# A change to a kernel

A Trainium2 kernel in raw Bass. Each change is traced through the code before it is run; then its result is given, and at the end why.

## The inputs

From the reference program:

~~~python
D_MODEL = 1024
BATCH = 1
SEQ = 1024
DEPTH = 1
DEC_BATCH = 8
DEC_SEQ = 8
PAST_LEN = 1024
PAGE_SIZE = 128
N_META = 16
HEAD_DIM = 64
N_HEADS_A = 8
N_HEADS_B = 8
N_IDX_HEADS = 8
IDX_DIM = 64
TOP_K_MAX = 256
Q_BLOCK = 128
ROPE_THETA = 10000.0
D_FF = 2816
CONV_W = 3
RMS_EPS = 1e-6
WIDTH_A = N_HEADS_A * HEAD_DIM
WIDTH_B = N_HEADS_B * HEAD_DIM
SPLIT_SIZES = (WIDTH_A, WIDTH_A, WIDTH_A, N_IDX_HEADS * IDX_DIM, IDX_DIM, N_IDX_HEADS,
               WIDTH_B, WIDTH_B, WIDTH_B, D_MODEL, D_MODEL)
IN_WIDTH = sum(SPLIT_SIZES)
kernel_name = 'hybrid_dsa_stickbreaking_convffn_step'
_drawn_inputs = setup_inputs
def setup_inputs(seed: int = 0) -> dict:
    key = jax.random.key(seed)
    ks = jax.random.split(key, 24)
    n_pages = PAST_LEN // PAGE_SIZE
    n_phys = (DEC_BATCH * n_pages * 5) // 4
    nrm = lambda k, shape, scale: jax.random.normal(k, shape, jnp.float32) * scale
    page_table = jax.random.permutation(ks[8], n_phys)[:DEC_BATCH * n_pages]
    page_table = page_table.reshape(DEC_BATCH, n_pages).astype(jnp.int32)
    return {
        'x_prompt': nrm(ks[0], (BATCH, SEQ, D_MODEL), 1.0),
        'x_sample': nrm(ks[1], (DEC_BATCH, DEC_SEQ, D_MODEL), 1.0),
        'cache_k_a': nrm(ks[2], (DEPTH, n_phys, PAGE_SIZE, N_HEADS_A, HEAD_DIM), 1.0),
        'cache_v_a': nrm(ks[3], (DEPTH, n_phys, PAGE_SIZE, N_HEADS_A, HEAD_DIM), 1.0),
        'cache_k_idx': nrm(ks[4], (DEPTH, n_phys, PAGE_SIZE, IDX_DIM), 1.0),
        'cache_k_b': nrm(ks[5], (DEPTH, n_phys, PAGE_SIZE, N_HEADS_B, HEAD_DIM), 1.0),
        'cache_v_b': nrm(ks[6], (DEPTH, n_phys, PAGE_SIZE, N_HEADS_B, HEAD_DIM), 1.0),
        'state_conv': nrm(ks[7], (DEPTH, DEC_BATCH, CONV_W - 1, D_FF), 1.0),
        'page_table': page_table,
        'meta_tokens': nrm(ks[9], (N_META, D_MODEL), 1.0),
        'g_attn': 1.0 + nrm(ks[10], (DEPTH, D_MODEL), 0.02),
        'w_in': nrm(ks[11], (DEPTH, D_MODEL, IN_WIDTH), D_MODEL ** -0.5),
        'w_branch_a': nrm(ks[12], (DEPTH, WIDTH_A, D_MODEL), WIDTH_A ** -0.5),
        'w_branch_b': nrm(ks[13], (DEPTH, WIDTH_B, D_MODEL), WIDTH_B ** -0.5),
        'w_o': nrm(ks[14], (DEPTH, D_MODEL, D_MODEL), D_MODEL ** -0.5),
        'g_ffn': 1.0 + nrm(ks[15], (DEPTH, D_MODEL), 0.02),
        'w_up': nrm(ks[16], (DEPTH, D_MODEL, 2 * D_FF), D_MODEL ** -0.5),
        'conv_w': nrm(ks[17], (DEPTH, CONV_W, D_FF), CONV_W ** -0.5),
        'conv_b': nrm(ks[18], (DEPTH, D_FF), 0.02),
        'w_down': nrm(ks[19], (DEPTH, D_FF, D_MODEL), D_FF ** -0.5),
        'g_final': 1.0 + nrm(ks[20], (D_MODEL,), 0.02),
    }
def setup_inputs(seed=0):
    import zlib
    import numpy as np
    out = dict(_drawn_inputs(seed))
    spreads = {}
    factors = {'g_attn': 2.88, 'g_ffn': 2.851, 'conv_b': 5.402, 'g_final': 2.923}
    for name, (base, spread) in spreads.items():
        noise = np.random.default_rng([zlib.crc32(name.encode()), seed]).standard_normal(out[name].shape)
        drawn = base * np.exp(spread * noise) if base else spread * noise
        out[name] = jnp.asarray(drawn.astype(out[name].dtype))
    for name, factor in factors.items():
        out[name] = (out[name] * factor).astype(out[name].dtype)
    return out
~~~

## The kernel

This version passes the check below. Parts that the changes do not touch are left out, as marked.

~~~python
from contextlib import ExitStack, contextmanager
import numpy as np
import concourse.bass as bass
import concourse.mybir as mybir
F32 = mybir.dt.float32
F32R = mybir.dt.float32r
BF16 = mybir.dt.bfloat16
I32 = mybir.dt.int32
ALU = mybir.AluOpType
ACT = mybir.ActivationFunctionType
AX = mybir.AxisListType
P = 128
# ... lines 13 to 22 left out
HD = 64
# ... lines 24 to 29 left out
NT = (NP_ROWS + P - 1) // P
ROWS = NT * P
# ... lines 32 to 45 left out
    def __init__(self, sem, n=0):
        self.sem, self.n = sem, n
# ... lines 48 to 55 left out
    at, places = 0, {}
# ... lines 57 to 62 left out
def norm_transpose(nc, ctx, tag, load_rows, x_all, sums, gamma, ident, hi, lo, load_constants, constants_in, prefetch):
    def sb(name, shape, dt=F32):
        return ctx.enter_context(nc.sbuf_tensor(f"{tag}_{name}", shape, dt))
    def sem(name):
        return nc.alloc_semaphore(f"{tag}_{name}")
# ... lines 68 to 75 left out
    turned = [ctx.enter_context(nc.psum_tensor(f"{tag}_turned{i}", [P, KC, P], F32)) for i in range(2)]
# ... lines 77 to 82 left out
    with nc.Block() as block:
        @block.sync
        def _(sp):
            for t in range(NT):
                sp.dma_start(x_all[:, t, :], load_rows[t]).then_inc(rows_in[t], 16)
                if t == 1:
                    sp.dma_start(gain[:], gamma.to_broadcast([P, D])).then_inc(gain_in, 16)
# ... lines 90 to 93 left out
        def _(act):
# ... lines 95 to 108 left out
            for t in range(NT):
                for g, (first, _) in enumerate(GROUPS):
                    if t + 1 == first:
# ... lines 112 to 117 left out
        def _(dve):
# ... lines 119 to 135 left out
            for t in range(NT + 1):
                for g, (first, _) in enumerate(GROUPS):
                    if t == first:
# ... lines 139 to 165 left out
def projections(nc, ctx, tag, w_in, cos, sin, hi, lo, w_raw, raw_in, done, proj, head, plain_pairs, behind, selection, load_ahead, load_between=None):
    def sb(name, shape, dt=F32):
        return ctx.enter_context(nc.sbuf_tensor(f"{tag}_{name}", shape, dt))
    def sem(name):
        return nc.alloc_semaphore(f"{tag}_{name}")
# ... lines 171 to 179 left out
    acc = [ctx.enter_context(nc.psum_tensor(f"{tag}_acc{s}", [P, 512], F32)) for s in range(RING)]
# ... lines 181 to 204 left out
    with nc.Block() as block:
# ... lines 206 to 259 left out
        def _(dve):
# ... lines 261 to 270 left out
            def rotary(k, v, t, width, turned):
                b = v % 2
                n = turned // HD
                half = HD // 2
                x = acc[v % RING][:, 0:turned].rearrange("p (h d) -> p h d", d=HD)
                halves = acc[v % RING][:, 0:turned].rearrange("p (h d) -> p h d", d=half)
                a = with_cos[b][:, 0:turned].rearrange("p (h d) -> p h d", d=half)
# ... lines 278 to 285 left out
                c_t = cos_sb[:, t, None, :].to_broadcast([P, 2 * n, half])
                dve.tensor_tensor(a, halves, c_t, ALU.mult)
                for to, fro in ((0, half), (half, 0)):
                    s_t = sin_sb[:, t, None, to:to + half].to_broadcast([P, n, half])
                    ins = dve.tensor_tensor(z[:, :, to:to + half], x[:, :, fro:fro + half], s_t, ALU.mult)
# ... lines 291 to 332 left out
    def __init__(self, sem, per, unit=1):
        self.sem, self.per, self.unit = sem, per, unit
# ... lines 335 to 362 left out
        at = (2 * u + s) * PAGES + j
# ... lines 364 to 366 left out
class PromptRows:
    def __init__(self, nc, ctx, proj):
        def sb(name, shape):
            return ctx.enter_context(nc.sbuf_tensor(f"pi_{name}", shape, F32))
# ... lines 371 to 381 left out
def sample_index(nc, ctx, proj, loads, rows, sel16, later, ident, scores_out):
    def sb(name, shape, dt=F32):
        return ctx.enter_context(nc.sbuf_tensor(f"si_{name}", shape, dt))
    def sem(name):
        return nc.alloc_semaphore(f"si_{name}")
# ... lines 387 to 396 left out
    turned = [ctx.enter_context(nc.psum_tensor(f"si_turned{i}", [P, 512], F32)) for i in range(3)]
    dots = [ctx.enter_context(nc.psum_tensor(f"si_dots{i}", [P, 512], F32)) for i in range(NC)]
    sums = [ctx.enter_context(nc.psum_tensor(f"si_sums{i}", [2 * NQ, 512], F32)) for i in range(2)]
    rows_in, weights_in, padded, stored = sem("rows_in"), sem("weights_in"), sem("padded"), sem("stored")
    weights_set, turns, turned_out, dotted, relued, summed, sums_out = (
        sem(x) for x in ("weights_set", "turns", "turned_out", "dotted", "relued", "summed", "sums_out"))
# ... lines 403 to 405 left out
    def half(s):
        return slice(s * HQ, (s + 1) * HQ)
    with nc.Block() as block:
# ... lines 409 to 429 left out
        def _(pe):
# ... lines 431 to 443 left out
            def dot(u):
                pe.wait_ge(turned_out, u + 1)
                for c, (a, n) in enumerate(CH):
                    if u:
                        pe.wait_ge(relued, NC * (u - 1) + c + 1)
                    for s in range(2):
                        ins = pe.matmul(dots[c][half(s), 0:n], q_t[u % 2][half(s), :], keys_t[u % 2][half(s), a:a + n],
# ... lines 451 to 516 left out
FULL_T = 2
INDEX_TILES = list(range(FULL_T, NT))
SCORE_AT, SCORES_W = packed(INDEX_TILES)
def prompt_index(nc, ctx, rows, sample_scores, ident, scores):
    def sb(name, shape, dt=F32):
        return ctx.enter_context(nc.sbuf_tensor(f"pi_{name}", shape, dt))
    def sem(name):
        return nc.alloc_semaphore(f"pi_{name}")
# ... lines 525 to 534 left out
    turned = [ctx.enter_context(nc.psum_tensor(f"pi_turned{i}", [P, 4, P], F32)) for i in range(2)]
    dots = [ctx.enter_context(nc.psum_tensor(f"pi_dots{i}", [P, 512], F32)) for i in range(RING)]
# ... lines 537 to 626 left out
class Bisection:
# ... lines 628 to 631 left out
    def __init__(self, nc, ctx, scores):
        n = len(INDEX_TILES)
        self.flags = ctx.enter_context(nc.sbuf_tensor("bi_flags", [P, SCORES_W], BF16))
        def sb(name, dt=F32):
            return ctx.enter_context(nc.sbuf_tensor(f"bi_{name}", [P, n], dt))
# ... lines 637 to 667 left out
    def part(self, dve, i, n, parts, bits):
        steps, tiles = self.steps, len(INDEX_TILES)
        for x in range(n * bits * tiles // parts, (n + 1) * bits * tiles // parts):
            b, j = divmod(x, tiles)
# ... lines 672 to 690 left out
class Selection:
# ... lines 692 to 694 left out
    def __init__(self, nc, ctx, search, spare):
# ... lines 696 to 698 left out
        self.low_half, self.high_half, self.carry = (
            ctx.enter_context(nc.sbuf_tensor(f"tk_{n}", [P, len(INDEX_TILES)], I32))
            for n in ("low_half", "high_half", "carry"))
        self.halves, self.ended, self.causal = (nc.alloc_semaphore(f"tk_{n}") for n in ("halves", "ended", "causal"))
    def place_first(self, nc, ctx):
        self.first = ctx.enter_context(nc.sbuf_tensor("tk_first", [P, FULL_T, FULL_T * P], BF16))
    def of_tile(self, t):
        if t < FULL_T:
            return self.first[:, t, 0:key_width(t)]
# ... lines 708 to 713 left out
            at = self.of_tile(t)[:, t * P:(t + 1) * P]
            ins = pool.affine_select(out=at, in_=at, compare_op=ALU.is_ge, fill=NEG, base=0,
                                     pattern=[[-1, P]], channel_multiplier=1).then_inc(self.causal, 1)
        pool.wait_ge(self.causal, 2 * FULL_T)
    def next_threshold(self, dve):
        search, thr = self.search, self.search.thr
        mag, cand, low_half, high_half = search.mag[:], search.cand[:], self.low_half[:], self.high_half[:]
        halves = self.halves
        dve.wait_ge(search.steps.sem, search.steps.at(search.TURNS - 1, search.STEPS * search.LAST - 1))
        dve.tensor_scalar(low_half, mag, 0xFFFF, None, ALU.bitwise_and)
        dve.tensor_scalar(high_half, mag, 0x7FFF0000, None, ALU.bitwise_and).then_inc(halves, 1)
        dve.wait_ge(halves, 1)
        dve.tensor_tensor(low_half, low_half, search.one[:], ALU.add).then_inc(halves, 1)
        dve.wait_ge(halves, 2)
        dve.tensor_scalar(self.carry[:], low_half, 0x10000, None, ALU.bitwise_and).then_inc(halves, 1)
        dve.wait_ge(halves, 3)
        dve.tensor_scalar(low_half, low_half, 0xFFFF, None, ALU.bitwise_and)
        dve.tensor_tensor(high_half, high_half, self.carry[:], ALU.add).then_inc(halves, 1)
        dve.wait_ge(halves, 4)
        dve.tensor_tensor(cand, high_half, low_half, ALU.bitwise_or).then_inc(self.ended, 1)
        dve.wait_ge(self.ended, 1)
        dve.tensor_tensor(thr[:], search.cand[:].bitcast(F32), search.sign[:], ALU.mult).then_inc(self.ended, 1)
        dve.wait_ge(self.ended, 2)
    def count_not_above(self, dve, j):
        ins = self.search.count_tile(dve, j, ALU.is_le)
        if j == len(INDEX_TILES) - 1:
            ins.then_inc(self.ended, 1)
    def choose(self, dve, j, step):
        ended, n = self.ended, 3 + self.PER * j + step
        search, t = self.search, INDEX_TILES[j]
        w = key_width(t)
        eq, rk, need = self.equal[:, 0:w], self.rank[:, 0:w], search.need[:, j:j + 1]
        dve.wait_ge(ended, n)
        if step == 0:
            dve.tensor_scalar(need, search.count[:, j:j + 1], BIG, BIG * (TOPK - w), ALU.mult, ALU.add).then_inc(ended, 1)
        elif step == 1:
            dve.tensor_scalar(eq, search.of_tile(j), search.thr[:, j:j + 1], BIG, ALU.is_equal, ALU.mult).then_inc(ended, 1)
        elif step == 2:
            dve.tensor_tensor_scan(rk, eq, eq, 0.0, ALU.add, ALU.bypass).then_inc(ended, 1)
        elif step == 3:
            dve.scalar_tensor_tensor(rk, rk, need, eq, ALU.is_le, ALU.mult).then_inc(ended, 1)
        else:
            dve.scalar_tensor_tensor(self.of_tile(t), search.flags_of(j), -BIG, rk, ALU.mult, ALU.add).then_inc(ended, 1)
    def part(self, dve, n, parts):
        tiles = len(INDEX_TILES)
        for x in range(n * self.PARTS // parts, (n + 1) * self.PARTS // parts):
            if x == 0:
                self.next_threshold(dve)
            if x < tiles:
                self.count_not_above(dve, x)
            else:
                self.choose(dve, *divmod(x - tiles, self.PER))
    def store(self, sp, sample_mask, stored):
        sp.dma_start(sample_mask, self.of_tile(NT - 1)[S_AT:P, 0:SK]).then_inc(stored, 16)
EXP_LN_SET = 6
def load_exp_ln(nc, act):
    act.add_instruction(mybir.InstLoadActFuncSet(name=nc.get_next_instruction_name(), engine=act.engine,
                                                 act_func_set_id=EXP_LN_SET))
def stick(nc, ctx, proj, ident, q_rows, k_rows, qk_in, selection, sample_mask, load_ahead, out_t):
    def sb(name, shape, dt=F32):
        return ctx.enter_context(nc.sbuf_tensor(f"st_{name}", shape, dt))
    def sem(name):
        return nc.alloc_semaphore(f"st_{name}")
    NS, NTB, R, TURN_LAG, USE_LAG = 4, 2, 4, 3, 4
    NG = PAIRS * NT
    QK = [("q", 0, 4), ("k", 0, 4), ("q", 4, 4), ("k", 4, 4), ("both", 8, 1)]
    QK_WITH = {6: (0, 1), 7: (2, 3), 8: (4,)}
    TURNS = [(g, hh, k0, min(4, g % NT + 1 - k0)) for g in range(NG) for hh in range(2) for k0 in range(0, g % NT + 1, 4)]
    jobs, scores_of, copies_of = 0, [], {}
    for b in range(len(QK)):
        copies_of[0, b] = jobs
        jobs += 1
    for g in range(NG):
        i, t = divmod(g, NT)
        scores_of.append([])
        for a, w in chunks(key_width(t)):
            for hh in range(2):
                scores_of[g].append((jobs, hh, a, w))
                jobs += 1
        for b in QK_WITH.get(t, ()) if i + 1 < PAIRS else ():
# ... lines 794 to 800 stand in the diff
    k_t = [sb(f"k_t{b}", [P, ROWS]) for b in range(2)]
    prob = [[sb(f"prob{b}_{hh}", [P, NP_ROWS]) for hh in range(2)] for b in range(R)]
    rest = [[sb(f"rest{b}_{hh}", [P, NP_ROWS]) for hh in range(2)] for b in range(R)]
    prob_t = [[sb(f"prob_t{b}_{hh}", [P, NT, P]) for hh in range(2)] for b in range(2)]
    o_all = [sb(f"o_all{b}", [P, ROWS]) for b in range(2)]
    forbidden, spread_one = sb("forbidden", [P, P], BF16), sb("spread_one", [P, P], BF16)
# ... lines 807 to 812 stand in the diff
    made, taken, scanned, weighed, turns, turns_out, used, o_out = (
        sem(x) for x in ("made", "taken", "scanned", "weighed", "turns", "turns_out", "used", "o_out"))
    tiled = proj.rearrange("(t p) n -> p t n", p=P)
    def half(hh):
        return slice(hh * HD, (hh + 1) * HD)
    with nc.Block() as block:
        @block.sync
        def _(sp):
            def load_qk(i):
                sp.dma_start(q_rows, tiled[:, :, O_QB + P * i:O_QB + P * (i + 1)]).then_inc(qk_in, 16)
                sp.dma_start(k_rows, tiled[:, :, O_KB + P * i:O_KB + P * (i + 1)]).then_inc(qk_in, 16)
            selection.store(sp, sample_mask, mask_stored)
            load_ahead(sp)
            for i in range(PAIRS):
                if i >= 2:
                    sp.wait_ge(used, (i - 1) * NT)
                sp.dma_start(v_rows[i % 2][:], tiled[:, :, O_VB + P * i:O_VB + P * (i + 1)]).then_inc(v_in[i % 2], 16)
                if i + 1 < PAIRS:
                    sp.wait_ge(made, copies_of[i, len(QK) - 1] + 1)
                    load_qk(i + 1)
                if i >= 1:
                    sp.wait_ge(o_out, i * len(O_GROUPS))
                    sp.dma_start(out_t[i - 1, :, 0:NP_ROWS], o_all[(i - 1) % 2][:, 0:NP_ROWS]).then_inc(stored[(i - 1) % 2], 16)
            sp.wait_ge(mask_stored, 16)
            sp.wait_ge(o_out, PAIRS * len(O_GROUPS))
            sp.dma_start(out_t[PAIRS - 1, :, 0:NP_ROWS], o_all[(PAIRS - 1) % 2][:, 0:NP_ROWS]
                         ).then_inc(stored[(PAIRS - 1) % 2], 16)
            for b in range(2):
                sp.wait_ge(stored[b], 16 * PAIRS // 2)
        @block.gpsimd
        def _(pool):
            pool.memset(forbidden[:], 0.0).then_inc(mask_made, 1)
            pool.wait_ge(mask_made, 1)
            pool.affine_select(out=forbidden[:], in_=forbidden[:], compare_op=ALU.is_gt, fill=NEG, base=0,
                               pattern=[[-1, P]], channel_multiplier=1).then_inc(mask_made, 1)
            pool.tensor_copy(spread_one[:], ident[:]).then_inc(mask_made, 1)
            selection.allow_all(pool)
            for g in range(NG):
                r, w = tile_rows(g % NT), key_width(g % NT)
                for hh in range(2):
                    pool.wait_ge(scanned, 2 * g + hh + 1)
                    x = prob[g % R][hh][0:r, 0:w - 1]
                    pool.tensor_tensor(x, x, rest[g % R][hh][0:r, 1:w], ALU.mult).then_inc(weighed, 1)
        @block.tensor
        def _(pe):
            def turn_qk(i, b):
                what, t0, n = QK[b]
                c = copies_of[i, b]
                if b == 0:
                    pe.wait_ge(qk_in, 32 * (i + 1))
                if c >= NS:
                    pe.wait_ge(taken, c - NS + 1)
                for t in range(t0, t0 + n):
                    for k, rows in enumerate([q_rows, k_rows] if what == "both" else [q_rows if what == "q" else k_rows]):
                        at = (t - t0 + k) * P
                        ins = pe.transpose(banks[c % NS][:, at:at + P], rows[:, t, :], ident[:])
                ins.then_inc(made, 1)
            def score(g):
                i, t = divmod(g, NT)
                r = tile_rows(t)
                if t == 0:
                    pe.wait_ge(taken, copies_of[i, len(QK) - 1] + 1)
                last = scores_of[g][-2][0]
                for c, hh, a, w in scores_of[g]:
                    if hh == 0:
                        pe.wait_ge(taken, c + 1 - NS + 1)
                    ins = pe.matmul(banks[c % NS][:, 0:w], q_t[i % 2][half(hh), t * P:(t + 1) * P],
                                    k_t[i % 2][half(hh), a:a + w], start=True, stop=True)
                    if c < last:
                        ins.then_inc(made, 1)
                for c, hh, a, w in scores_of[g][-2:]:
                    at = slice(t * P - a, t * P - a + r)
                    pe.matmul(banks[c % NS][0:r, at], spread_one[0:r, 0:r], forbidden[0:r, 0:r], start=False, stop=True,
                              skip_group_check=True).then_inc(made, 1)
            def turn(g):
                r = tile_rows(g % NT)
                for c in turns_of[g]:
                    hh, k0, n = TURNS[c][1:]
                    pe.wait_ge(weighed, 2 * g + hh + 1)
                    if c >= NTB:
                        pe.wait_ge(turns_out, c - NTB + 1)
                    for j in range(n):
                        kt = k0 + j
                        w = tile_rows(kt)
                        ins = pe.transpose(turned[c % NTB][0:w, j, 0:r], prob[g % R][hh][0:r, kt * P:kt * P + w],
                                           ident[0:r, 0:r])
                    ins.then_inc(turns, 1)
            def use(g):
                i, t = divmod(g, NT)
                r = tile_rows(t)
                if t == 0:
                    pe.wait_ge(v_in[i % 2], 16 * (i // 2 + 1))
                pe.wait_ge(turns_out, turns_of[g][-1] + 1)
                b = i * len(O_GROUPS) + group_of[t]
                first, last = O_GROUPS[group_of[t]]
                at = (t - first) * P
                if t == first and b >= 2:
                    pe.wait_ge(o_out, b - 1)
                for kt in range(t + 1):
                    w = tile_rows(kt)
                    for hh in range(2):
                        ins = pe.matmul(o[b % 2][half(hh), at:at + r], v_rows[i % 2][0:w, kt, half(hh)],
                                        prob_t[g % 2][hh][0:w, kt, 0:r], start=kt == 0, stop=kt == t,
                                        skip_group_check=True)
                ins.then_inc(used, 1)
            for b in range(len(QK)):
                turn_qk(0, b)
            pe.wait_ge(mask_made, 3)
            for n in range(NG + USE_LAG):
                if n < NG:
                    score(n)
                    i, t = divmod(n, NT)
                    for b in QK_WITH.get(t, ()) if i + 1 < PAIRS else ():
                        turn_qk(i + 1, b)
                if n >= USE_LAG:
                    use(n - USE_LAG)
                if TURN_LAG <= n < NG + TURN_LAG:
                    turn(n - TURN_LAG)
        @block.scalar
        def _(act):
            def take_qk(i, b):
                what, t0, n = QK[b]
                c = copies_of[i, b]
                act.wait_ge(made, c + 1)
                if b == 0 and i >= 2:
                    act.wait_ge(made, scores_of[(i - 1) * NT - 1][-1][0] + 1)
                at = slice(t0 * P, (t0 + n) * P)
                if what in ("q", "both"):
                    ins = act.activation(q_t[i % 2][:, at], banks[c % NS][:, 0:n * P], ACT.Copy, scale=HD ** -0.5)
                if what in ("k", "both"):
                    from_k = P if what == "both" else 0
                    ins = act.activation(k_t[i % 2][:, at], banks[c % NS][:, from_k:from_k + n * P], ACT.Copy)
                ins.then_inc(taken, 1)
            def open_tile(g):
                r = tile_rows(g % NT)
                if g >= R:
                    act.wait_ge(weighed, 2 * (g - R + 1))
                    act.wait_ge(turns, turns_of[g - R][-1] + 1)
                for c, hh, a, w in scores_of[g]:
                    act.wait_ge(made, c + 1)
                    act.activation(rest[g % R][hh][0:r, a:a + w], banks[c % NS][0:r, 0:w], ACT.Sigmoid, scale=-1.0)
                    act.activation(prob[g % R][hh][0:r, a:a + w], banks[c % NS][0:r, 0:w], ACT.Sigmoid).then_inc(taken, 1)
            def take_turns(g):
                r = tile_rows(g % NT)
                if g >= 2:
                    act.wait_ge(used, g - 1)
                for c in turns_of[g]:
                    hh, k0, n = TURNS[c][1:]
                    w = tile_rows(k0)
                    act.wait_ge(turns, c + 1)
                    act.activation(prob_t[g % 2][hh][0:w, k0:k0 + n, 0:r], turned[c % NTB][0:w, 0:n, 0:r],
                                   ACT.Copy).then_inc(turns_out, 1)
            for b in range(len(QK)):
                take_qk(0, b)
            for n in range(NG + TURN_LAG):
                if n < NG:
                    open_tile(n)
                    i, t = divmod(n, NT)
                    for b in QK_WITH.get(t, ()) if i + 1 < PAIRS else ():
                        take_qk(i + 1, b)
                if n >= TURN_LAG:
                    take_turns(n - TURN_LAG)
        @block.vector
        def _(dve):
            def evacuate(i, k):
                first, last = O_GROUPS[k]
                b = i * len(O_GROUPS) + k
                dve.wait_ge(used, i * NT + last)
                if k == 0 and i >= 2:
# ... lines 982 to 994 stand in the diff
                    if t + 1 == O_GROUPS[group_of[t]][1]:
                        evacuate(i, group_of[t])
def sparse(nc, ctx, proj, ident, q_rows, k_rows, rows_in, selection, out_t, loads):
    def sb(name, shape, dt=F32):
        return ctx.enter_context(nc.sbuf_tensor(f"sp_{name}", shape, dt))
    def sem(name):
        return nc.alloc_semaphore(f"sp_{name}")
    NS, NTB, R = 4, 2, 3
    DOTS = [(t, c, a, w, hh) for t in range(NT) for c, (a, w) in enumerate(chunks(key_width(t))) for hh in range(2)]
    TURNS = [(t, hh, k0, min(4, t + 1 - k0)) for t in range(NT) for hh in range(2) for k0 in range(0, t + 1, 4)]
    dots_of = [[c for c, d in enumerate(DOTS) if d[0] == t] for t in range(NT)]
    turns_of = [[c for c, d in enumerate(TURNS) if d[0] == t] for t in range(NT)]
    assert NT % R == 0
    v_rows = sb("v_rows", [P, NT, P])
    q_t, k_t = sb("q_t", [P, ROWS]), sb("k_t", [P, ROWS])
    prob = [[sb(f"prob{b}_{hh}", [P, NP_ROWS]) for hh in range(2)] for b in range(R)]
    prob_t = [[sb(f"prob_t{b}_{hh}", [P, NT, P]) for hh in range(2)] for b in range(2)]
    top = [sb(f"top{b}", [P, 2, 4]) for b in range(R)]
    low = [sb(f"low{b}", [P, 2]) for b in range(R)]
    total = [sb(f"total{b}", [P, 2]) for b in range(R)]
    part = [sb(f"part{b}", [P, 2]) for b in range(R)]
    o_all = sb("o_all", [P, ROWS])
    dots = [ctx.enter_context(nc.psum_tensor(f"sp_dots{b}", [P, 512], F32)) for b in range(NS)]
    turned = [ctx.enter_context(nc.psum_tensor(f"sp_turned{b}", [P, 4, P], F32)) for b in range(NTB)]
    o = [ctx.enter_context(nc.psum_tensor(f"sp_o{b}", [P, P], F32)) for b in range(2)]
    v_in = sem("v_in")
    qk_turned = Steps(sem("qk_turned"), 5)
    qk_out = Steps(sem("qk_out"), 5)
    dotted = Steps(sem("dotted"), len(DOTS))
    masked = Steps(sem("masked"), len(DOTS))
    lowest = Steps(sem("lowest"), NT)
    powered = Steps(sem("powered"), 2 * NT)
    parted = Steps(sem("parted"), NT)
    shared = Steps(sem("shared"), 2 * NT)
    turns = Steps(sem("turns"), len(TURNS))
    turns_out = Steps(sem("turns_out"), len(TURNS))
    used = Steps(sem("used"), NT)
    o_out = Steps(sem("o_out"), NT)
    stored = Steps(sem("stored"), 1, 16)
    tiled = proj.rearrange("(t p) n -> p t n", p=P)
    QK = [("q", 0, 4), ("k", 0, 4), ("q", 4, 4), ("k", 4, 4), ("both", 8, 1)]
    def half(hh):
        return slice(hh * HD, (hh + 1) * HD)
    with nc.Block() as block:
        @block.sync
        def _(sp):
            stored.credit(sp)
            def load_rows(i):
                sp.dma_start(q_rows[:], tiled[:, :, bass.ds(O_QA + P * i, P)]).then_inc(rows_in, 16)
                sp.dma_start(k_rows[:], tiled[:, :, bass.ds(O_KA + P * i, P)]).then_inc(rows_in, 16)
            def body(i, last):
                sp.wait_ge(used.sem, used.at(i, -1))
                sp.dma_start(v_rows[:], tiled[:, :, bass.ds(O_VA + P * i, P)]).then_inc(v_in, 16)
                if not last:
                    sp.wait_ge(qk_turned.sem, qk_turned.at(i, 4))
                    load_rows(i + 1)
                load_ahead(i)
                sp.wait_ge(o_out.sem, o_out.at(i, NT - 1))
                sp.dma_start(out_t[bass.ds(i, 1), :, 0:NP_ROWS].rearrange("a p n -> p (a n)"),
                             o_all[:, 0:NP_ROWS]).then_inc(stored.sem, 16)
            def load_ahead(i):
                if i == 0:
                    sp.wait_ge(loads.numbers_in, 16)
                    numbers.extend(loads.page_numbers(sp, h) for h in range(2))
                    loads.load_rows(sp, loads.A)
                    loads.load_rows(sp, loads.B)
                    loads.load_masks(sp)
                if i < 3:
                    loads.load_keys(sp, i, numbers[i % 2])
                if i >= 1:
                    loads.load_values(sp, i - 1, numbers[(i - 1) % 2])
            numbers = []
            loads.load_numbers(sp)
            for i in range(PAIRS):
                body(i, i == PAIRS - 1)
            sp.wait_ge(stored.sem, stored.at(PAIRS - 1, 0))
        @block.tensor
        def _(pe):
            for x in (qk_turned, dotted, turns, used):
                x.credit(pe)
            banks = [x[:] for x in dots] + [turned[0][:].rearrange("p a n -> p (a n)")]
            def score(i, t):
                for c in dots_of[t]:
                    a, w, hh = DOTS[c][2:]
                    if hh == 0:
                        pe.wait_ge(qk_out.sem, qk_out.at(i, 4 if t == 0 else max(2 * (t // 4) + (t < NT - 1), 4 * (a > 0))))
                        pe.wait_ge(masked.sem, masked.at(i, last_user(c + 1, NS, len(DOTS))))
                    pe.matmul(dots[c % NS][:, 0:w], q_t[half(hh), t * P:(t + 1) * P], k_t[half(hh), a:a + w],
                              start=True, stop=True).then_inc(dotted.sem, 1)
            def turn(i, t):
                r = tile_rows(t)
                for c in turns_of[t]:
                    hh, k0, n = TURNS[c][1:]
                    wait_apart(pe, (shared, i, 2 * t + hh), (turns_out, i, last_user(c, NTB, len(TURNS))))
                    for j in range(n):
                        kt = k0 + j
                        w = tile_rows(kt)
                        ins = pe.transpose(turned[c % NTB][0:w, j, 0:r], prob[t % R][hh][0:r, kt * P:kt * P + w],
                                           ident[0:r, 0:r])
                    ins.then_inc(turns.sem, 1)
            def use(i, t):
                r = tile_rows(t)
                pe.wait_ge(turns_out.sem, turns_out.at(i, turns_of[t][-1]))
                pe.wait_ge(o_out.sem, o_out.at(i, last_user(t, 2, NT)))
                for kt in range(t + 1):
                    w = tile_rows(kt)
                    for hh in range(2):
                        ins = pe.matmul(o[t % 2][half(hh), 0:r], v_rows[0:w, kt, half(hh)],
                                        prob_t[t % 2][hh][0:w, kt, 0:r], start=kt == 0, stop=kt == t)
# ... lines 1104 to 1160 left out
        def _(dve):
            for x in (masked, lowest, parted, shared, o_out):
                x.credit(dve)
            with dve.Fori(0, PAIRS) as i:
                def evacuate(t):
                    dve.wait_ge(used.sem, used.at(i, t))
                    if t == 0:
                        dve.wait_ge(stored.sem, stored.at(i, -1))
                    r = tile_rows(t)
                    dve.tensor_copy(o_all[:, t * P:t * P + r], o[t % 2][:, 0:r]).then_inc(o_out.sem, 1)
                for n in range(NT + 1):
# ... lines 1172 to 1197 left out
                    if n >= 4:
                        evacuate(n - 4)
                for t in range(NT + 1 - 4, NT):
                    evacuate(t)
class SampleLoads:
# ... lines 1203 to 1209 left out
    def __init__(self, nc, ctx, proj, caches, pages, sample_mask):
        def sb(name, shape, dt=F32):
            return ctx.enter_context(nc.sbuf_tensor(f"sa_{name}", shape, dt, side="right"))
        def sem(name):
            return nc.alloc_semaphore(f"sa_{name}")
# ... lines 1215 to 1257 left out
def sample_attn(nc, ctx, loads, own2, spread, mine, strict, forbid, ident, out_ts, next_weights, next_place, next_in):
    def sb(name, shape, dt=F32):
        return ctx.enter_context(nc.sbuf_tensor(f"sa_{name}", shape, dt))
    def sem(name):
        return nc.alloc_semaphore(f"sa_{name}")
# ... lines 1263 to 1280 left out
    z = [ctx.enter_context(nc.psum_tensor(f"sa_z{b}", [P, 3, 512], F32)) for b in range(2)]
    turned = [ctx.enter_context(nc.psum_tensor(f"sa_turned{k}", [P, 512], F32)) for k in range(2)]
# ... lines 1283 to 1303 left out
    with nc.Block() as block:
# ... lines 1305 to 1333 left out
        def _(pool):
# ... lines 1335 to 1340 left out
            for b in range(2):
                for i in range(NB // 2):
                    ins = pool.tensor_tensor(q_wide[b][:, i, :, :], q_rows[b][:, i:i + 1, :].to_broadcast([P, 2, HD]),
                                             own2[:, :, None].to_broadcast([P, 2, HD]), ALU.mult)
                ins.then_inc(widened, 1)
            for u in range(NU):
# ... lines 1347 to 1350 left out
                pool.tensor_tensor(prob_new[:], prob[b][:, None, PAST:SK].to_broadcast([P, NB, NQ]),
                                   mine[:, u // 2, :, None].to_broadcast([P, NB, NQ]), ALU.mult).then_inc(new_spread, 1)
# ... lines 1353 to 1541 left out
        def _(dve):
# ... lines 1543 to 1572 left out
            def sum_from_end(u):
                n = 3 * (u // 2)
                dve.wait_ge(softened, n + 2)
                dve.tensor_tensor_scan(least[:, ::-1], soft[:, ::-1], soft[:, ::-1], 0.0, ALU.add,
                                       ALU.bypass).then_inc(softened, 1)
# ... lines 1578 to 1585 left out
            def keep_own(u):
# ... lines 1587 to 1590 left out
                mask = own2[:, :, None].to_broadcast([P, 2, HD])
# ... lines 1592 to 1625 left out
def merge(nc, ctx, proj, out_ts, w_in, hi, lo, x_all, ident, w_o, w_o_in):
    def sb(name, shape, dt=F32):
        return ctx.enter_context(nc.sbuf_tensor(f"me_{name}", shape, dt))
    def sem(name):
        return nc.alloc_semaphore(f"me_{name}")
# ... lines 1631 to 1634 left out
    acc = [ctx.enter_context(nc.psum_tensor(f"me_acc{b}", [P, 2, 512], F32)) for b in range(2)]
    turned = ctx.enter_context(nc.psum_tensor("me_turned", [P, KC, P], F32))
# ... lines 1637 to 1644 left out
    with nc.Block() as block:
# ... lines 1646 to 1677 left out
        def _(pe):
# ... lines 1679 to 1685 left out
            for t in range(NT):
                pe.wait_ge(o_lo_made, t + 1)
                for b in range(2):
                    if t:
                        pe.wait_ge(gated, 2 * (t - 1) + b + 1)
                    for c in range(PAIRS):
# ... lines 1692 to 1694 left out
                        for half in range(2):
                            at = slice(half * 512, (half + 1) * 512)
                            out = acc[b][:, half, :]
# ... lines 1698 to 1759 left out
def output_norm(nc, ctx, load_rows, w_in, gamma, ident, hi, lo, x_all, load_up):
    def sb(name, shape, dt=F32):
        return ctx.enter_context(nc.sbuf_tensor(f"wo_{name}", shape, dt))
    def sem(name):
        return nc.alloc_semaphore(f"wo_{name}")
# ... lines 1765 to 1769 left out
    acc = [ctx.enter_context(nc.psum_tensor(f"wo_acc{b}", [P, 2, 512], F32)) for b in range(RING)]
    turned = ctx.enter_context(nc.psum_tensor("wo_turned", [P, KC, P], F32))
# ... lines 1772 to 1781 left out
    with nc.Block() as block:
        @block.sync
        def _(sp):
            sp.dma_start(gain[:], gamma.to_broadcast([P, D])).then_inc(gain_in, 16)
# ... lines 1786 to 1812 left out
        def _(pe):
# ... lines 1814 to 1820 left out
            for t in range(NT):
# ... lines 1822 to 1824 left out
                for c in range(KC):
                    if t == 0:
                        pe.wait_ge(lo_made, c + 1)
                    for half in range(2):
                        n = slice(half * 512, (half + 1) * 512)
                        out = acc[t % RING][:, half, :]
# ... lines 1831 to 1877 left out
def ffn(nc, ctx, up_raw, up_in, load_up, w_down, conv_w, conv_b, state, hi, lo, x_all, sums, conv_out):
    def sb(name, shape, dt=F32):
        return ctx.enter_context(nc.sbuf_tensor(f"ff_{name}", shape, dt))
    def sem(name):
        return nc.alloc_semaphore(f"ff_{name}")
    NG, W = 3, PACKED // 3
# ... lines 1884 to 1898 left out
    up = [ctx.enter_context(nc.psum_tensor(f"ff_up{b}", [P, W], F32)) for b in range(UP_RING)]
    down = [ctx.enter_context(nc.psum_tensor(f"ff_down{b}", [P, 512], F32)) for b in range(DOWN_RING)]
# ... lines 1901 to 1921 left out
    with nc.Block() as block:
        @block.sync
        def _(sp):
# ... lines 1925 to 1930 left out
            def body(k, parity, first, last):
# ... lines 1932 to 1934 left out
                if not first:
# ... lines 1936 to 1946 left out
        def _(pe):
            def product(k, parity):
                pe.wait_ge(up_lo_made, k + 1)
                for u in range(2 * NG):
                    half, group = u // NG, u % NG
# ... lines 1952 to 1955 left out
                    for c in range(KC):
                        w, w_rest = up_hi[parity][:, half, c, :], up_lo[parity][:, half, c, :]
# ... lines 1958 to 1961 left out
            def product_down(k, parity):
                pe.wait_ge(g_lo_made, k + 1)
                pe.wait_ge(down_lo_made, k + 1)
                for v in range(ND):
                    t, half = v // 2, v % 2
                    n = (ND * parity + v) % DOWN_RING
                    pe.wait_ge(down_added.sem, down_added.at(k, v - DOWN_RING))
                    at, cols = slice(t * P, (t + 1) * P), slice(half * 512, (half + 1) * 512)
# ... lines 1970 to 1972 left out
            def body(k, parity, first, last):
                product(k, parity)
                if not first:
# ... lines 1976 to 1979 left out
        def _(act):
# ... lines 1981 to 1995 left out
            def body(k, parity, first, last):
# ... lines 1997 to 2008 left out
                if not first:
# ... lines 2010 to 2030 left out
        def _(dve):
# ... lines 2032 to 2049 left out
            def add_down(k, parity):
                for v in range(ND):
                    t, half = v // 2, v % 2
                    n = (ND * parity + v) % DOWN_RING
                    dve.wait_ge(down_done, ND * k + v + 1)
                    at = x_all[:, t, half * 512:(half + 1) * 512]
                    dve.wait_ge(down_added.sem, down_added.at(k, v - ND))
                    dve.tensor_tensor(at, at, down[n][:], ALU.add).then_inc(down_added.sem, 1)
            def body(k, parity, first, last):
                if not first:
# ... lines 2060 to 2062 left out
                if not first:
# ... lines 2064 to 2071 left out
                if not first:
# ... lines 2073 to 2088 left out
                if not first:
# ... lines 2090 to 2094 left out
def norm_out(nc, ctx, x_all, sums, gain, y):
    def sb(name, shape, dt=F32):
        return ctx.enter_context(nc.sbuf_tensor(f"no_{name}", shape, dt))
    def sem(name):
        return nc.alloc_semaphore(f"no_{name}")
# ... lines 2100 to 2104 left out
    with nc.Block() as block:
        @block.sync
        def _(sp):
            sp.dma_start(gain_sb[:], gain.to_broadcast([P, D])).then_inc(gain_in, 16)
# ... lines 2109 to 2132 left out
def program(nc, a, y, proj, conv_out):
# ... lines 2134 to 2138 left out
    with ExitStack() as whole:
# ... lines 2140 to 2202 left out
        with nc.cleanup_on_exit():
            with ExitStack() as scope:
# ... lines 2205 to 2210 left out
                with ExitStack() as wide:
# ... lines 2212 to 2217 left out
                    def load_up(sp, k):
                        for half in range(2):
                            sp.dma_start(up_raw[:, half, :, :],
                                         up_cols[:, :, bass.ds(half * DFF + k * P, P)]).then_inc(up_in, 16)
# ... lines 2222 to 2247 left out
    before = np.arange(NQ)[None] < query[:, None]
# ... lines 2249 to 2291 left out
~~~

## The check

Each version is built for the chip and then run in the instruction-level simulator with its race detector on. The run must end, and the outputs must be finite and agree with the reference within bounds. A version can fail by a data race, a semaphore race, a deadlock, NaN or inf, wrong values, a read of memory that it has not written, or a refusal by the build. The simulator fills memory that was never written with NaN and refuses most reads of bytes that still belong to an earlier tile.

## Change 1, to the kernel above

~~~diff
--- before.py
+++ after.py
@@ -794,7 +794,7 @@
             copies_of[i + 1, b] = jobs
             jobs += 1
     turns_of = [[c for c, d in enumerate(TURNS) if d[0] == g] for g in range(NG)]
-    O_GROUPS = [(0, 4), (4, 8), (8, NT)]
+    O_GROUPS = [(0, 3), (3, 6), (6, NT)]
     group_of = [next(k for k, (a, b) in enumerate(O_GROUPS) if a <= t < b) for t in range(NT)]
     v_rows = [sb(f"v_rows{b}", [P, NT, P]) for b in range(2)]
     q_t = [sb(f"q_t{b}", [P, ROWS]) for b in range(2)]
@@ -807,6 +807,8 @@
     banks = [ctx.enter_context(nc.psum_tensor(f"st_banks{b}", [P, 512], F32)) for b in range(NS)]
     turned = [ctx.enter_context(nc.psum_tensor(f"st_turned{b}", [P, 4, P], F32)) for b in range(NTB)]
     o = [ctx.enter_context(nc.psum_tensor(f"st_o{b}", [P, 4 * P], F32)) for b in range(2)]
+    unused = o[0][:, 3 * P:3 * P + 1]
+    unused_set = sem("unused_set")
     mask_made, mask_stored = sem("mask_made"), sem("mask_stored")
     v_in = [sem(f"v_in{b}") for b in range(2)]
     stored = [sem(f"stored{b}") for b in range(2)]
@@ -982,13 +984,15 @@
                     dve.wait_ge(stored[i % 2], 16 * (i // 2))
                 w = min(last * P, NP_ROWS) - first * P
                 dve.tensor_copy(o_all[i % 2][:, first * P:first * P + w], o[b % 2][:, 0:w]).then_inc(o_out, 1)
+            dve.memset(unused, 1.0).then_inc(unused_set, 1)
+            dve.wait_ge(unused_set, 1)
             for n in range(NG + USE_LAG + 1):
                 if n < NG:
                     r, w = tile_rows(n % NT), key_width(n % NT)
                     for hh in range(2):
                         dve.wait_ge(taken, max(c for c, h2, _, _ in scores_of[n] if h2 == hh) + 1)
                         x = rest[n % R][hh][0:r, 0:w]
-                        dve.tensor_tensor_scan(x[:, ::-1], x[:, ::-1], x[:, ::-1], 1.0, ALU.mult,
+                        dve.tensor_tensor_scan(x[:, ::-1], x[:, ::-1], unused[0:r, :].to_broadcast([r, w]), 1.0, ALU.mult,
                                                ALU.bypass).then_inc(scanned, 1)
                 if n >= USE_LAG + 1:
                     i, t = divmod(n - USE_LAG - 1, NT)
~~~

### Trace

1. The diff, hunk by hunk.
 - `O_GROUPS` changes from 4, 4 and 1 tiles to 3, 3 and 3. It feeds `group_of`, the column `at` in `use`, the `o_out` waits and `evacuate`.
 - `unused = o[0][:, 3 * P:3 * P + 1]` names column 384 of PSUM tensor `st_o0`. Semaphore `unused_set` is new.
 - VectorE gains a memset of that column and a wait on it.
 - The scan's second data operand changes from `x[:, ::-1]` in SBUF to `unused[0:r, :].to_broadcast([r, w])` in PSUM.

2. Groups, by hand. In `use`, `at = (t - first) * P` gives 0, 128, 256 for t = 0, 1, 2, for 3, 4, 5 and for 6, 7, 8. The highest column written is 383. `evacuate` copies `w` = 384, 384 and `min(1152, NP_ROWS) - 768`, at most 384. The destination starts at 0, 384 and 768 in `o_all`. Column 384 of `o[0]` is therefore touched by no matmul and no copy, and the three ranges still tile the row.

3. Do the `o_out` counts still agree? There are still three groups per pair, so `i * len(O_GROUPS)` is unchanged. Group b = 2 begins at g = 6 and waits `o_out >= 1`. PE reaches `use(6)` at n = 10. VectorE evacuates group 0 at n - 5 = 2, so n = 7, after scans that need only scores up to tile 7, already issued by PE. Group b = 3 begins at g = 9 (PE n = 13) and waits for 2; group 1 (t = 5) is evacuated at n = 10. The last group, b = 3*PAIRS - 1, ends at t = 8 and is evacuated on the last trip, n = NG + 4. No cycle arises.

4. Is column 384 written before it is read? `dve.memset(unused, 1.0).then_inc(unused_set, 1)` followed by `dve.wait_ge(unused_set, 1)` precedes every scan on the same queue. The memset covers all P partitions and is fp32, legal for a PSUM write. PE `use(0)` cannot be running then, since it needs `turns_out`, which needs `weighed`, which needs `scanned` from the first scans. Initialisation is closed.

5. Operand legality and value. The scan has one SBUF tensor and one PSUM tensor; the Trainium skill's PSUM page allows VectorE at most one tensor input from PSUM, so this form fits. `ALU.bypass` as the second operation leaves the second operand out of the result, so the running product stays the same. A `start` matmul clears status bits of the bank, not data, so column 384 keeps 1.0.

6. Who else uses the bank of `o[0]` while a scan reads it? `o[b]` is `[P, 4 * P]` F32, 2048 bytes per partition, one whole bank. The scan now reads that bank for all `w` elements on partitions 0 to r-1. PE writes it in `use(g)` for every even b: `pe.matmul(o[b % 2][half(hh), at:at + r], ...)`, on partitions 0-63 and 64-127. Same bank, same quadrants, different columns.

7. Is there an order between them? Take g = 0. At PE n = 4: `score(4)`, then `use(0)`, which waits for `v_in[0] >= 16` and `turns_out` past the turns of tile 0, then writes `o[0]`. VectorE at n = 4 waits only for `taken` of the scores of tile 4, then runs two scans reading `o[0]`. `taken` orders the scan after ScalarE's sigmoids, which follow `score(4)`. Nothing makes the scan wait for `used >= 1`, and nothing makes `use(0)` wait for `scanned` of tile 4. Its chain reaches only the scan of tile 0. The two may overlap.

8. A middle trip: `use(1)` at PE n = 5 and `use(2)` at n = 6 also write `o[0]`, while scans of tiles 5 and 6 read it. The only `used` wait on VectorE is inside `evacuate`, reached first at n = 7 for `used >= 3`. The scans at 4, 5 and 6 stand before it. At pair 1, b = 4 is even and tiles 12 to 14 repeat the pattern. Before the change the scan touched SBUF only, and `evacuate` read `o[b % 2]` under `used`, with `o_out` guarding reuse. The new read has no such pair of waits.

9. Does disjoint addressing save it? The PSUM page states that TensorE writing and VectorE reading one bank and quadrant together is a collision even at disjoint columns, and that the guard must be by bank. The scans are long streams, recurring every trip beside several matmuls, so overlap is very likely.

10. Weighing: grouping, counts, initialisation and values hold. The fault met first is the PSUM bank conflict between the scans' reads of `o[0]` and `use`'s writes, from about tiles 1 to 4 onward. The forecast is a data race report.

Verdict before the run: it fails with a data race (chance of passing: 6 in 100).

### Result

The version failed with a data race.

~~~text
PsumBankConflict: PSUM bank conflict (core 0): PE WRITE(st_o0) and the earlier DVE READ(st_o0) both use PSUM bank 6, partitions 0-31, and nothing orders them: the earlier instruction is DVE instruction #731 and engine PE is only synchronized with DVE instructions through #725.
Prior Instruction I-8252 : DVE TensorScalarPtr wait:S[st_taken]>=13 out=[dt.float32@st_rest3_1_set+511:[[1040, 128], [-1, 512]]] in=[dt.float32@st_rest3_1_set+511:[[1040, 128], [-1, 512]], 1, dt.float32@st_o0_set+384:[[512, 128], [0, 512]]] op0=AluOpType.mult reverse0=False op1=AluOpType.bypass reverse1=False apply_transpose=False is_tensor_scalar_addr=False is_scalar_tensor_tensor=True is_tensor_tensor_scan=True negate_second_output=False  update:S[st_scanned]++1
Current Instruction I-6186 :  PE Matmult wait:S[st_turns_out]>=2 out=[dt.float32@st_o0_set:[[512, 64], [1, 128]]] in=[dt.float32@st_prob_t0_0_set:[[1152, 128], [1, 128]], dt.float32@st_v_rows0_set:[[1152, 128], [1, 64]]] start_tensor_calc=True stop_tensor_calc=True tile_size=(128, 64) tile_position=(0, 0) 
~~~

## Trying a fix

Steps 6 to 9 found this: PE I-6186, which waits for `st_turns_out` >= 2, is the matmul of `use(0)` into `st_o0`. DVE #731, I-8252, is a scan reading `st_o0_set+384`, and PE is synchronized only through #725. A repair must give the column a bank that PE never writes; `NS` = 3 frees one of eight.

~~~diff
--- before.py
+++ after.py
@@ -775,5 +775,5 @@
     def sem(name):
         return nc.alloc_semaphore(f"st_{name}")
-    NS, NTB, R, TURN_LAG, USE_LAG = 4, 2, 4, 3, 4
+    NS, NTB, R, TURN_LAG, USE_LAG = 3, 2, 4, 3, 4
     NG = PAIRS * NT
     QK = [("q", 0, 4), ("k", 0, 4), ("q", 4, 4), ("k", 4, 4), ("both", 8, 1)]
@@ -808,5 +808,6 @@
     turned = [ctx.enter_context(nc.psum_tensor(f"st_turned{b}", [P, 4, P], F32)) for b in range(NTB)]
     o = [ctx.enter_context(nc.psum_tensor(f"st_o{b}", [P, 4 * P], F32)) for b in range(2)]
-    unused = o[0][:, 3 * P:3 * P + 1]
+    idle = ctx.enter_context(nc.psum_tensor("st_idle", [P, 512], F32))
+    unused = idle[:, 0:1]
     unused_set = sem("unused_set")
     mask_made, mask_stored = sem("mask_made"), sem("mask_stored")
~~~

The scans now share no bank with PE or ScalarE, and the PSUM total stays at 3 + 2 + 2 + 1 = 8 banks. The new risk is the shorter score ring. Its waits all use `NS`: before the pair c, c + 1, PE waits for c - 1 takes, which covers job c - 2, already signalled by `made`. The mask matmuls hold only two banks, so no cycle should arise. An order that rested on four banks is the remaining doubt. Chance of passing: 90 in 100.

The patched version passed the check.

The run confirms that the conflict is gone with the 3, 3, 3 grouping and the PSUM operand kept, and that the score ring ends without deadlock at `NS` = 3; the patched version was not run on a chip. The patch cures the fault. A bank of its own was not the only repair: waits that order every scan against every `use` that writes `st_o0`, or a column in SBUF, would also end the conflict. With the column in `st_idle`, the 3, 3, 3 grouping is no longer needed to free a column. The patch gives up one score bank, so PE can run one job less ahead of ScalarE's takes. No other printed place needs mending. Speed was not timed.

## Why change 1 failed

The deciding rule is in the Trainium skill's PSUM page: engines are kept apart by bank and quadrant, not by column. The check counts an operand that `ALU.bypass` discards as read. Before the change the scans touched SBUF alone, and the copies out of `o` were guarded by `used` and `o_out`.

If a chip fetches that operand too, which was not run, it would be harmed when the accesses overlap: the page says a TensorE write beside a VectorE read raises `PSUM_COLLISION`, disjoint columns included, and the run completes with status 1004. Colliding reads mostly return wrong data, but `ALU.bypass` discards the value of this one.

The trace in hindsight. The forecast was right. Steps 6 and 7 decided it: the same bank and quadrants, and a chain from `use(0)` that "reaches only the scan of tile 0". Step 7 took tile 4 as its example; the message's scan, over 512 elements of `st_rest3_1`, is tile 3, hh 1, within step 10's "tiles 1 to 4". The failing run settles that, to the check, an operand discarded by `ALU.bypass` still counts as a read of the bank. It had built and had run the memset and the first scans, so it bears out step 4 and the operand's legality in step 5, but it stopped too early to test steps 2 and 3 or the values. The patched version keeps the 3, 3, 3 grouping, the memset of 1.0 and the broadcast PSUM operand, and its pass bears out the grouping, the counts and the values. With the column in a bank of its own, it does not test whether column 384 of `st_o0` stays untouched or keeps 1.0 through the matmuls.

To carry over. When a constant or dummy operand is moved into spare columns of a PSUM tensor, check that a semaphore chain puts every other engine's access to that whole bank and quadrant before or after each use of the operand, even if the columns are disjoint and the operand's value is discarded.
